# A change to a kernel

A Trainium2 kernel in raw Bass. Each change is traced through the code before it is run; then its result is given, and at the end why.

## The inputs

From the reference program:

~~~python
D_MODEL = 1024
BATCH = 1
SEQ = 512
DEPTH = 1
N_META = 16
BLOCK_Q = 128
RMS_EPS = 1e-6
FOX_HEADS = 8
FOX_HEAD_DIM = 64
FOX_WIDTH = FOX_HEADS * FOX_HEAD_DIM
FORGET_BIAS_INIT = 3.0
MLA_HEADS = 8
MLA_Q_RANK = 384
MLA_KV_RANK = 256
MLA_NOPE_DIM = 64
MLA_ROPE_DIM = 32
MLA_QK_DIM = MLA_NOPE_DIM + MLA_ROPE_DIM
MLA_V_DIM = 64
MLA_WIDTH = MLA_HEADS * MLA_V_DIM
ROPE_THETA = 10000.0
MIX_WIDTH = FOX_WIDTH + MLA_WIDTH
IN_SPLITS = [FOX_WIDTH, FOX_WIDTH, FOX_WIDTH, FOX_HEADS, MLA_Q_RANK, MLA_KV_RANK, MLA_ROPE_DIM]
IN_OFFSETS = [sum(IN_SPLITS[:i + 1]) for i in range(len(IN_SPLITS) - 1)]
IN_COLS = sum(IN_SPLITS)
N_GROUPS = 4
EXPERTS_PER_GROUP = 8
N_EXPERTS = N_GROUPS * EXPERTS_PER_GROUP
TOP_K = 2
D_EXPERT = 256
kernel_name = "hymba_fox_mla_hier_moe"
_drawn_inputs = setup_inputs
def setup_inputs(seed: int = 0) -> dict:
    key = jax.random.key(seed)
    ks = jax.random.split(key, 24)
    f32 = jnp.float32
    def nrm(k, shape, scale):
        return jax.random.normal(k, shape, f32) * scale
    def gain(k, shape):
        return 1.0 + 0.02 * jax.random.normal(k, shape, f32)
    return {
        "x": nrm(ks[0], (BATCH, SEQ, D_MODEL), 1.0),
        "meta_tokens": nrm(ks[1], (N_META, D_MODEL), 1.0),
        "g_attn": gain(ks[2], (DEPTH, D_MODEL)),
        "w_in": nrm(ks[3], (DEPTH, D_MODEL, IN_COLS), D_MODEL ** -0.5),
        "b_f": FORGET_BIAS_INIT + 0.1 * jax.random.normal(ks[4], (DEPTH, FOX_HEADS), f32),
        "g_fox_q": gain(ks[5], (DEPTH, FOX_HEAD_DIM)),
        "g_fox_k": gain(ks[6], (DEPTH, FOX_HEAD_DIM)),
        "g_q_lat": gain(ks[7], (DEPTH, MLA_Q_RANK)),
        "w_uq": nrm(ks[8], (DEPTH, MLA_Q_RANK, MLA_HEADS * MLA_QK_DIM), MLA_Q_RANK ** -0.5),
        "g_kv_lat": gain(ks[9], (DEPTH, MLA_KV_RANK)),
        "w_ukv": nrm(ks[10], (DEPTH, MLA_KV_RANK, MLA_HEADS * (MLA_NOPE_DIM + MLA_V_DIM)), MLA_KV_RANK ** -0.5),
        "g_mla_q": gain(ks[11], (DEPTH, MLA_QK_DIM)),
        "g_mla_k": gain(ks[12], (DEPTH, MLA_QK_DIM)),
        "g_fox_out": gain(ks[13], (DEPTH, FOX_WIDTH)),
        "g_mla_out": gain(ks[14], (DEPTH, MLA_WIDTH)),
        "w_o": nrm(ks[15], (DEPTH, MIX_WIDTH, D_MODEL), MIX_WIDTH ** -0.5),
        "g_ffn": gain(ks[16], (DEPTH, D_MODEL)),
        "w_group": nrm(ks[17], (DEPTH, D_MODEL, N_GROUPS), D_MODEL ** -0.5),
        "b_group": nrm(ks[18], (DEPTH, N_GROUPS), 0.01),
        "w_expert": nrm(ks[19], (DEPTH, D_MODEL, N_EXPERTS), D_MODEL ** -0.5),
        "b_expert": nrm(ks[20], (DEPTH, N_EXPERTS), 0.01),
        "w1": nrm(ks[21], (DEPTH, N_EXPERTS, D_MODEL, D_EXPERT), D_MODEL ** -0.5),
        "w3": nrm(ks[22], (DEPTH, N_EXPERTS, D_MODEL, D_EXPERT), D_MODEL ** -0.5),
        "w2": nrm(ks[23], (DEPTH, N_EXPERTS, D_EXPERT, D_MODEL), D_EXPERT ** -0.5),
    }
def setup_inputs(seed=0):
    import zlib
    import numpy as np
    out = dict(_drawn_inputs(seed))
    spreads = {}
    factors = {'g_fox_q': 2.904,
     'g_fox_k': 3.538,
     'g_q_lat': 3.333,
     'g_kv_lat': 2.785,
     'g_mla_q': 3.109,
     'g_mla_k': 3.626,
     'g_fox_out': 2.803,
     'g_mla_out': 3.446,
     'g_ffn': 3.317,
     'b_group': 6.445,
     'b_expert': 4.269}
    for name, (base, spread) in spreads.items():
        noise = np.random.default_rng([zlib.crc32(name.encode()), seed]).standard_normal(out[name].shape)
        drawn = base * np.exp(spread * noise) if base else spread * noise
        out[name] = __import__('jax').numpy.asarray(drawn.astype(out[name].dtype))
    for name, factor in factors.items():
        out[name] = (out[name] * factor).astype(out[name].dtype)
    return out
~~~

## The kernel

This version passes the check below. Parts that the changes do not touch are left out, as marked.

~~~python
from contextlib import ExitStack
import concourse.bass as bass
from concourse import mybir
F32 = mybir.dt.float32
F32R = mybir.dt.float32r
BF16 = mybir.dt.bfloat16
I32 = mybir.dt.int32
U32 = mybir.dt.uint32
ALU = mybir.AluOpType
ACT = mybir.ActivationFunctionType
X = mybir.AxisListType.X
P = 128
# ... lines 13 to 15 left out
D = 1024
SEQ = 512
META = 16
L = SEQ + META
NT = SEQ // P
MT = NT
TOKEN_TILES = [MT] + list(range(NT))
DK = D // P
H = 8
HD = 64
FOX = H * HD
FOX_AUG = HD + 4
QR = 384
KVR = 256
ROPE = 32
HALF = ROPE // 2
NOPE = 64
MQK = NOPE + ROPE
MLA_AUG = MQK + 1
MLA = H * HD
QRK = QR // P
KVRK = KVR // P
QUP = H * MQK
KVUP = H * (NOPE + HD)
# ... lines 40 to 43 left out
F = 256
FK = F // P
SLOTS = 64
RING = 6
HOLD = 4
# ... lines 49 to 51 left out
BLOCKS = {
# ... lines 53 to 63 left out
def cols(t):
    return slice(t * P, t * P + rows(t))
def key_cols(t):
    return slice(0, META) if t == MT else slice(META + t * P, META + (t + 1) * P)
def block_cols(j):
    return slice(L - P, L) if j == MT else slice(j * P, (j + 1) * P)
# ... lines 70 to 79 left out
def projection_plan():
# ... lines 81 to 84 left out
    for n, u in enumerate(units):
# ... lines 86 to 91 left out
        if 1 <= n <= len(SPREAD):
            steps.append(("spread", (SPREAD[n - 1], MT)))
# ... lines 94 to 98 left out
def build(nc, a, out, slots=SLOTS):
    units, steps, turns = projection_plan()
    unit_no = {u: n for n, u in enumerate(units)}
    turn_no = {u: n for n, u in enumerate(turns)}
    by_act = lambda u: u[0] in ("k", "q")
    by_dve = lambda u: u[0] in ("ffcq", "ckv", "cum")
    staged = [u for u in turns if u[0] not in ("x", "cum")]
    stage_no = {u: n for n, u in enumerate(staged)}
    headed = [u for u in units if u[0] in ("k", "q")]
    head_no = {u: n for n, u in enumerate(headed)}
    rooted = [("x", t) for t in TOKEN_TILES] + [u for u in units if u in headed or u in staged]
    root_no = {u: n for n, u in enumerate(rooted)}
    up_units = [("kv", t) for t in TOKEN_TILES] + [("uq", t) for t in range(NT)]
    NU = len(up_units)
    TILE_ORDER = list(reversed(range(NT)))
    LAST = NT - 1
    with ExitStack() as ctx:
        sem_names = {}
        def sem(name):
            sem_names[name] = ctx.enter_context(nc.semaphore(name))
            return sem_names[name]
        end = [ARENA]
        def place(name, shape, dt, offset):
            return nc.alloc_sbuf_tensor_at(name, shape, dt, offset=offset)
# ... lines 123 to 131 left out
        SLOT = (2 * DK * F + FK * D) * 4
        ring = region(HOLD * SLOT)
# ... lines 134 to 157 left out
        w_uq = place("w_uq", [P, QRK, QUP], F32, ring + 3 * SLOT)
        w_ukv = place("w_ukv", [P, KVRK, KVUP], F32, ring + 3 * SLOT + QRK * QUP * 4)
        past_up = ring + 3 * SLOT + QRK * QUP * 4 + KVRK * KVUP * 4
        rope_cs = place("rope_cs", [P, NT, ROPE], F32, past_up)
        rope_k = place("rope_k", [P, NT + 1, ROPE], F32, past_up + NT * ROPE * 4)
# ... lines 163 to 165 left out
        WO_A = DK // 2
# ... lines 167 to 180 left out
        mixT = place("mixT", [P, DK, SEQ], F32, r_moe)
# ... lines 182 to 186 left out
        cqT = place("cqT", [P, QRK, SEQ], F32, r_l)
        ckvT = place("ckvT", [P, KVRK, L], F32, r_l + QRK * SEQ * 4)
# ... lines 189 to 191 left out
        ysb = place("ysb", [slots, D], F32, r_l + 4096)
        w_ob = place("w_ob", [P, DK - WO_A, D], F32, ring + 3 * SLOT)
        HALF_K = DK // 2
        wo_hi = [place(f"wo_hi{b}", [P, HALF_K, D], F32R, ring + SLOT * (1 - b)) for b in range(2)]
        wo_lo = [place("wo_lo0", [P, HALF_K, D], F32R, ring + 2 * SLOT),
                 place("wo_lo1", [P, HALF_K, D], F32R, ring + 3 * SLOT)]
        mix_hi = [place(f"mix_hi{b}", [P, HALF_K, SEQ], F32R, ring + SLOT * (1 - b) + HALF_K * D * 4)
                  for b in range(2)]
        assert (DK - WO_A) * D * 4 <= QRK * QUP * 4 + KVRK * KVUP * 4
        u2T = place("u2T", [P, DK, P], F32, r_l + 4096)
        w_route = place("w_route", [P, DK, ROUTE], F32, r_l + 8192)
        zero_i = place("zero_i", [P, P], I32, r_l)
        iota_i = place("iota_i", [P, slots], I32, r_l + P * 4)
        r_p = region(9216)
        scale_x = [place(f"scale_x{j}", [P, P], F32, r_p + 3072 + 512 * j) for j in range(NT + 1)]
        sq = [place(f"sq{b}", [P, QUP], F32, r_p + 3072 * b) for b in range(2)]
        rope_g = place("rope_g", [P, H, ROPE], F32, r_p + 6144)
        rope_t = place("rope_t", [P, 4, H, HALF], F32, r_p + 7168)
        ST = H * MLA_AUG * 4
        r_s = region(2 * ST)
        probT = [place(f"probT{b}", [P, 3, 512], F32, r_p + 6144 * b) for b in range(2)]
        sums_s = [place(f"sums_s{b}", [P, SEQ], F32, ring + narrow + SEQ * 4 * b) for b in range(2)]
        assert r_p + 12288 <= r_s + 2 * ST and narrow + 2 * SEQ * 4 <= SLOT
        scrap = place("scrap", [P, D], F32, r_s)
        u2n = [place(f"u2n{b}", [P, DK, P], F32, at) for b, at in enumerate((r_s, r_l))]
        st_fox = [place(f"st_fox{b}", [P, H, FOX_AUG], F32, r_s + ST * b) for b in range(2)]
        st_lat = [place(f"st_lat{b}", [P, QRK, P], F32, r_s + ST * b) for b in range(2)]
        st_mla = [place(f"st_mla{b}", [P, H, MLA_AUG], F32, r_s + ST * b) for b in range(2)]
        part = {"v": place("part_v", [P, FOX], F32, r_l + QRK * SEQ * 4),
                "k": place("part_k", [P, FOX], F32, r_l + QRK * SEQ * 4 + FOX * 4),
# ... lines 222 to 229 stand in the diff
        ones = place("ones", [P, P], F32, r_tri + P * 4)
        tok_hot = place("tok_hot", [P, NT, 2, NE], F32, r_tri)
        causal = new("causal", [P, P], BF16)
        last_rows = new("last_rows", [P, 1])
        identb = new("identb", [P, P], BF16)
        before = new("before", [P, P], BF16)
# ... lines 236 to 240 left out
        g_ql = new("g_ql_c", [P, QRK])
        g_kvl = new("g_kvl_c", [P, KVRK])
# ... lines 243 to 245 left out
        gr_k = new("gr_k", [P, ROPE])
# ... lines 247 to 251 left out
        kr = new("kr", [P, NT + 1, ROPE])
        r_kr = region((NT + 1) * ROPE * 4)
        krr = place("krr", [P, NT + 1, ROPE], F32, r_kr)
        cums = place("cums", [P, 3, NT + 1, H], BF16, r_kr)
        kr_ss = new("kr_ss", [P, NT + 1])
        ss = [new(f"ss{b}", [P, H]) for b in range(2)]
        root = [new(f"root{b}", [P, H]) for b in range(2)]
        rinv = [new(f"rinv{b}", [P, H]) for b in range(2)]
        nmax = [new(f"nmax{b}", [P, NT]) for b in range(2)]
# ... lines 261 to 301 left out
        eps_c = new("eps_c", [P, 1])
        over = new("over", [P, 1], I32)
        assert end[0] <= 229344
        ps = ctx.enter_context(nc.psum_tensor("ps", [P, 8, 512], F32))
        def pair(b, n):
            return ps[:, b:b + 2, :].rearrange("p a n -> p (a n)")[:, 0:n]
# ... lines 308 to 311 left out
        ident_made, early_in, late_in = sem("ident_made"), sem("early_in"), sem("late_in")
# ... lines 313 to 315 left out
        wup_in, route_in = sem("wup_in"), sem("route_in")
# ... lines 317 to 327 left out
        up_done, up_squares, up_sums, up_roots = sem("up_done"), sem("up_squares"), sem("up_sums"), sem("up_roots")
        up_vals, up_staged, up_turned, up_out = sem("up_vals"), sem("up_staged"), sem("up_turned"), sem("up_out")
        narrowed, max_scored, maxed = sem("narrowed"), sem("max_scored"), sem("maxed")
        row_turned, row_out = sem("row_turned"), sem("row_out")
        scored, exped, pv_done, o_done = sem("scored"), sem("exped"), sem("pv_done"), sem("o_done")
        o_copied, sums_inv = sem("o_copied"), sem("sums_inv")
# ... lines 334 to 337 left out
        rope_in, fox_added = sem("rope_in"), sem("fox_added")
# ... lines 339 to 380 left out
        def value_heads(j):
            return vals[:, j, :, 0:3:2, :]
# ... lines 383 to 386 left out
        MAX_ORDER = [3, 2, 1, 0]
        def query_keys(i):
            return META + P * (i + 1)
        def max_scores(i):
            n = query_keys(i)
            if i == 3:
                return pair(3, n)
            bank, c0 = {2: (4, META), 1: (5, 0), 0: (5, query_keys(1))}[i]
            return ps[:, bank, c0:c0 + n]
# ... lines 396 to 401 left out
        GS = 2 * H
        ROW, OUT = 7, 6
# ... lines 404 to 409 left out
            def step(instruction):
                count[0] += 1
                instruction.then_inc(signal, 1)
                eng.wait_ge(signal, count[0])
            return step
        def turn_freed(eng, n):
# ... lines 416 to 418 left out
            if turns[n][0] == "x":
                if n == len(TOKEN_TILES) - 1:
                    eng.wait_ge(u_lo_made, 1)
            elif u[0] == "x":
                eng.wait_ge(u_lo_made, n - 1)
            elif by_act(u):
                eng.wait_ge(turn_act, sum(by_act(v) for v in turns[:n - 1]))
# ... lines 426 to 431 stand in the diff
            return ps[:, b0:b0 + 2, 0:DK // 2 * r].rearrange("p q (k n) -> p q k n", n=r)
        def halves_x(tile, j):
            return tile[:, :, key_cols(TOKEN_TILES[j])].rearrange("p (q k) n -> p q k n", q=2)
        def unit_emptied(eng, n):
            of_act = lambda u: u[0] == "v"
            if of_act(units[n]):
                eng.wait_ge(v_copied, sum(of_act(u) for u in units[:n + 1]))
            else:
                eng.wait_ge(unit_freed, sum(not of_act(u) for u in units[:n + 1]))
        block = ctx.enter_context(nc.Block())
        EARLY, LATE = 7, 8
        @block.sync
        def _(sp):
            sp.dma_start(xm[:, :], a["meta_tokens"]).then_inc(x_in[MT], 16)
# ... lines 446 to 448 left out
            for b in BLOCK_ORDER:
                c0, n = BLOCKS[b]
                if b == BLOCK_ORDER[1]:
                    sp.wait_ge(early_in, EARLY * 16)
                sp.dma_start(w_in[b][:, :, :], w_in_v[:, :, c0:c0 + n]).then_inc(win_in[b], 16)
# ... lines 454 to 458 left out
            sp.dma_start(w_uq[:, :, :], a["w_uq"][0].rearrange("(p k) n -> p k n", k=QRK)).then_inc(wup_in, 16)
            sp.dma_start(w_ukv[:, :, :], a["w_ukv"][0].rearrange("(p k) n -> p k n", k=KVRK)).then_inc(wup_in, 16)
            rope_v = a["rope"]
            sp.dma_start(rope_cs[:, :, :], rope_v[0:SEQ, :].rearrange("(t p) c -> p t c", p=P)).then_inc(rope_in, 16)
            sp.dma_start(rope_k[0:META, 0, :], rope_v[SEQ:L, :]).then_inc(rope_in, 16)
            sp.dma_start(rope_k[META:P, 0, :], rope_v[0:P - META, :]).then_inc(rope_in, 16)
            sp.dma_start(rope_k[:, 1:NT, :], rope_v[P - META:NT * P - META, :].rearrange("(t p) c -> p t c", p=P)
                         ).then_inc(rope_in, 16)
            sp.dma_start(rope_k[:, MT, :], rope_v[SEQ - P:SEQ, :]).then_inc(rope_in, 16)
            sp.dma_start(w_oa[:, :, :], w_o_v[:, 0:WO_A, :]).then_inc(wo_in[0], 16)
            sp.wait_ge(up_done, NU)
            sp.dma_start(w_ob[:, :, :], w_o_v[:, WO_A:, :]).then_inc(wo_in[1], 16)
            sp.wait_ge(up_out, NU)
# ... lines 472 to 476 left out
            sp.wait_ge(scored, 3 * GS)
            sp.wait_ge(pv_done, GS)
# ... lines 479 to 535 left out
        def _(pool):
# ... lines 537 to 540 left out
            with nc.allow_non_contiguous_dma("small vectors"):
                def early(dst, src):
                    pool.dma_start(dst, src).then_inc(early_in, 16)
                def late_const(dst, src):
                    pool.dma_start(dst, src).then_inc(late_in, 16)
# ... lines 546 to 597 left out
            def narrow_mla(n, u):
                pool.wait_ge(up_out, n + 1)
                kind, t = u
                wide, slim, c = (qT, qTb, cols(t)) if kind == "uq" else (kT, kTb, new_cols(t))
                pool.tensor_copy(slim[0:MLA_AUG, :, c], wide[0:MLA_AUG, :, c]).then_inc(narrowed, 1)
# ... lines 603 to 621 left out
            def square_chunk(c):
                group, c0 = c // (DK // 2), c // (DK // 2) * DK // 2
                pool.wait_ge(o_done, c + 1)
# ... lines 625 to 711 left out
        def _(act):
            step = stepper(act, act_step)
            def u_high(j):
                act.wait_ge(turned, j + 1)
                act.activation(halves_x(uT_hi, j), turned_x(j), ACT.Copy).then_inc(u_hi_made, 1)
# ... lines 717 to 728 left out
            for j, t in enumerate(TOKEN_TILES):
                r = rows(t)
                src = xm[:, :] if t == MT else x[:, t, :]
                act.wait_ge(x_in[t], 16)
                step(act.activation(scrap[0:r, :], src, ACT.Square, accum_out=ss[0][0:r, j:j + 1]))
                act.activation(root[0][0:r, j:j + 1], ss[0][0:r, j:j + 1], ACT.Sqrt, scale=1.0 / D,
                               bias=eps_c[0:r, :]).then_inc(roots_made, 1)
# ... lines 736 to 743 left out
            def empty_turn(u):
# ... lines 745 to 748 left out
                src = pair(4 + 2 * (n % 2), H * r)[0:FOX_AUG, :].rearrange("p (h c) -> p h c", h=H)
# ... lines 750 to 753 left out
                act.activation(dst, src, ACT.Copy, scale=gc_fox[which][:, :]).then_inc(turn_act, 1)
            def copy_part(m):
# ... lines 756 to 758 left out
                act.activation(part[b][:, 0:w], ps[:, (m + 3) % 4, 0:w], ACT.Copy).then_inc(part_copied, 1)
            for n, u in enumerate(units):
                b, t = u
                r = unit_rows(u)
                bank = ps[0:r, n % 4, :]
# ... lines 764 to 770 left out
                if b == "v":
                    if t == MT:
                        act.wait_ge(masks_made, 10)
                    act.activation(value_heads(t), bank.rearrange("p (m two c) -> p m two c", two=2, c=HD), ACT.Copy,
                                   scale=last_rows[:, :] if t == MT else 1.0).then_inc(v_copied, 1)
                elif b in ("k", "q"):
# ... lines 777 to 779 left out
                    act.activation(sq[m % 2][0:r, 0:FOX], bank, ACT.Square).then_inc(squares_made, 1)
                    act.wait_ge(sums_made, m + 1)
                    k = root_no[u]
                    act.activation(root[k % 2][0:r, :], ss[k % 2][0:r, :], ACT.Sqrt, scale=1.0 / HD,
                                   bias=eps_c[0:r, :]).then_inc(roots_made, 1)
                elif b == "ckv" or t != MT:
# ... lines 786 to 788 left out
                    w, c0 = (KVR, 0) if b == "ckv" else (QR, H)
# ... lines 790 to 794 left out
                    act.activation(root[k % 2][0:r, 0:1], ss[k % 2][0:r, 0:1], ACT.Sqrt, scale=1.0 / w,
                                   bias=eps_c[0:r, :]).then_inc(roots_made, 1)
                if u == ("ffcq", NT - 1):
# ... lines 798 to 800 left out
                    act.activation(ff_e[:, :, :], ff_e[:, :, :], ACT.Exp, scale=-1.0).then_inc(ff_exp, 1)
                    act.wait_ge(ff_exp, 1)
                    act.activation(ff_e[:, :, :], ff_e[:, :, :], ACT.Ln, bias=1.0).then_inc(ff_log, 1)
                if split_next:
                    w_high(split_next)
                if n >= 2 and by_act(units[n - 2]):
                    empty_turn(units[n - 2])
            for u in units[-2:]:
                if by_act(u):
# ... lines 810 to 816 stand in the diff
                act.wait_ge(h_made, p + 1)
                if p >= 2:
                    act.wait_ge(u2_stored[p % 2], 16 * (p // 2))
                act.activation(u2n[p % 2][:, :, :].rearrange("p k n -> p (k n)"), x[:, TILE_ORDER[p], :],
                               ACT.Square, accum_out=ss[p % 2][:, 2:3]).then_inc(h_squares, 1)
            def h_root(p):
                act.wait_ge(h_squares, p + 1)
                act.activation(root[p % 2][:, 2:3], ss[p % 2][:, 2:3], ACT.Sqrt, scale=1.0 / D,
                               bias=eps_c[:, :]).then_inc(h_rooted, 1)
            def load_root_table():
                act.activation(junk[:, 0:1], eps_c[:, :], ACT.Sqrt)
            def h_scale(p):
                act.wait_ge(h_inv, p + 1)
                act.activation(u2n[p % 2][:, :, :], x[:, TILE_ORDER[p], :].rearrange("p (n k) -> p k n", k=DK),
                               ACT.Copy, scale=rinv[p % 2][:, 2:3]).then_inc(u2_made, 1)
                act.wait_ge(u2_made, p + 1)
                i = TILE_ORDER[p]
                act.dma_start(u2_rows[i * P:(i + 1) * P, :], u2n[p % 2][:, :, :].rearrange("p k n -> p (k n)")
                              ).then_inc(u2_stored[p % 2], 16)
            def route_exps(p):
                act.wait_ge(gmax_made, p + 1)
                act.activation(gexp[:, :], lg[:, 0:NG], ACT.Exp, bias=wt[:, 0:1],
# ... lines 839 to 844 stand in the diff
                               ).then_inc(wo_hi_made, 1)
                act.wait_ge(o_done, c + 1)
                act.activation(mix_hi[c // HALF_K][:, c % HALF_K, :], mixT[:, c, :], ACT.Copy).then_inc(mix_hi_made, 1)
            def attend(ph):
                g0 = ph * H
                at = HD if ph == 0 else MQK
                def shift_row(g):
                    act.wait_ge(row_turned, g + 1)
                    act.activation(qT[at:at + 1, g % H, :], ps[0:1, ROW, :], ACT.Copy).then_inc(row_out, 1)
                def exp(g, b):
                    act.wait_ge(scored, 3 * g + b + 1)
                    if g >= 2:
                        act.wait_ge(pv_done, g - 1)
                    w = BANK_WIDTH[b]
                    act.activation(probT[g % 2][:, b, 0:w], ps[:, b, 0:w], ACT.Exp).then_inc(exped, 1)
                def copy_output(g):
                    to, by = out_rows(g), sum_rows(g)
                    act.wait_ge(pv_done, g + 1)
                    if g >= 4 and g % 2 == 0:
                        act.wait_ge(o_done, g // 2 - 1)
                    act.activation(sums_s[g // 2 % 2][to, :], ps[by, OUT, :], ACT.Copy).then_inc(o_copied, 1)
                    act.activation(mixT[to, g // 2, :], ps[to, OUT, :], ACT.Copy).then_inc(o_copied, 1)
                shift_row(g0)
                for g in range(g0, g0 + H):
                    for b in range(3):
                        exp(g, b)
                    if g + 1 < g0 + H:
# ... lines 872 to 910 stand in the diff
            act.wait_ge(o_done, DK)
            for c in range(HALF_K, DK):
                split_high(c)
            load_root_table()
            root_of_squares(1)
# ... lines 916 to 922 left out
            def copy_hidden(it, s, first=False):
# ... lines 924 to 928 left out
                act.activation(hsb[b][:, :], ps[:, 2 + b, 0:F], ACT.Copy).then_inc(hs_out, 1)
# ... lines 930 to 936 left out
            def store_rows(it, s, first=False):
# ... lines 938 to 942 left out
                act.activation(yh[b][:, :], ps[:, 6 + b, :], ACT.Copy).then_inc(y_copied, 1)
# ... lines 944 to 963 left out
            with act.If(tripped > 0):
                for b in range(2):
                    act.wait_ge(y_stored[b], 16 * NE // 2)
                with act.Fori(0, NE) as e:
                    with act.Fori(1, SEQ // slots) as c:
# ... lines 969 to 974 left out
                        act.activation(ysb[:, :], pair(4, D)[0:slots, :], ACT.Copy).then_inc(fb_y_out, 1)
        @block.vector
        def _(dve):
            step = stepper(dve, dve_step)
            dve.memset(eps_c[:, :], EPS).then_inc(eps_made, 1)
# ... lines 980 to 1029 left out
            def empty_turn(u):
# ... lines 1031 to 1034 left out
                bank = ps[:, 4 + 2 * (n % 2), :]
                if b == "cum":
                    dve.tensor_copy(cum[:, :, :], bank[:, 0:(NT + 1) * H].rearrange("p (t h) -> p t h", h=H)
                                    ).then_inc(turn_dve, 1)
                    dve.wait_ge(turn_dve, sum(by_dve(v) for v in turns[:n + 1]))
# ... lines 1040 to 1044 left out
                else:
                    dst, g, kk, c = ((cqT, g_ql, QRK, cols(t)) if b == "ffcq" else
                                     (ckvT, g_kvl, KVRK, new_cols(t)))
                    src = bank[:, 0:kk * r].rearrange("p (k n) -> p k n", k=kk)
                    if b == "ckv" and t == MT:
                        src, r = src[:, :, P - META:], META
# ... lines 1051 to 1054 left out
            for n, u in enumerate(units):
                b, t = u
                r = unit_rows(u)
                bank = ps[0:r, n % 4, :]
# ... lines 1059 to 1067 left out
                if u in stage_no:
# ... lines 1069 to 1081 left out
                    if u in head_no:
                        st = st_fox[m % 2]
# ... lines 1084 to 1093 left out
                    else:
                        kk, c0, w = (KVRK, 0, KVR) if b == "ckv" else (QRK, H, QR)
# ... lines 1096 to 1115 left out
            def split_low(c):
                b, k = c // HALF_K, c % HALF_K
                dve.wait_ge(wo_hi_made, c + 1)
                dve.scalar_tensor_tensor(out=wo_lo[b][:, k, :], in0=wo_chunk(c), scalar=g_mix[:, c:c + 1],
                                         in1=wo_hi[b][:, k, :].bitcast(F32), op0=ALU.mult, op1=ALU.subtract
                                         ).then_inc(wo_lo_made, 1)
                dve.wait_ge(mix_hi_made, c + 1)
                dve.wait_ge(sq_read, c + 1)
                dve.tensor_tensor(mix_lo[b][:, k, :], mixT[:, c, :], mix_hi[b][:, k, :].bitcast(F32), ALU.subtract
                                  ).then_inc(mix_lo_made, 1)
# ... lines 1126 to 1136 left out
            def invert_mix(group):
                dve.wait_ge(mix_rooted, group + 1)
                dve.reciprocal(mix_rinv[:, group * NT:(group + 1) * NT], mix_root[:, group * NT:(group + 1) * NT]
                               ).then_inc(mix_inv, 1)
                dve.wait_ge(mix_inv, group + 1)
            def h_inverse(p):
                dve.wait_ge(h_rooted, p + 1)
                dve.reciprocal(rinv[p % 2][:, 2:3], root[p % 2][:, 2:3]).then_inc(h_inv, 1)
# ... lines 1145 to 1187 left out
            def weigh(p):
# ... lines 1189 to 1193 left out
                step(dve.reciprocal(coef[:, i, 0:1], wt[:, 6:7]))
                step(dve.tensor_tensor(coef[:, i, 1:2], coef[:, i, 0:1], wt[:, 4:5], ALU.mult))
            def positions(p):
                i = TILE_ORDER[p]
                dve.wait_ge(ranked, p + 1)
                step(dve.tensor_tensor(rprod[:, :, :], ehots[:, i, :, :],
                                       ps[:, RANKS, 64:64 + NE].unsqueeze(1).to_broadcast([P, 2, NE]), ALU.mult))
                step(dve.tensor_reduce(ranks_all[:, i, :], rprod[:, :, :], X, ALU.add))
                for k in range(2):
                    ins = dve.tensor_scalar(slot_hot[:, i, k, :].rearrange("p (q s) -> p q s", q=2),
                                            iota_f[:, :].unsqueeze(1).to_broadcast([P, 2, slots]),
                                            ranks_all[:, i, k:k + 1], None, ALU.is_equal)
# ... lines 1206 to 1234 stand in the diff
                dve.tensor_tensor(tmp[2], a1, sin, ALU.mult)
# ... lines 1236 to 1251 stand in the diff
                                           sq[n % 2][0:r, 0:H * NOPE].rearrange("p (h c) -> p h c", h=H), X, ALU.add))
                    dve.tensor_scalar(ss[n % 2][0:r, :], ss[n % 2][0:r, :], kr_ss[0:r, t:t + 1], None, ALU.add
                                      ).then_inc(up_sums, 1)
                else:
                    dve.tensor_reduce(ss[n % 2][0:r, :], sq[n % 2][0:r, :].rearrange("p (h c) -> p h c", h=H), X,
                                      ALU.add).then_inc(up_sums, 1)
                dve.wait_ge(up_roots, n + 1)
                step(dve.reciprocal(rinv[n % 2][0:r, :], root[n % 2][0:r, :]))
                if n >= 2:
                    dve.wait_ge(up_turned, n - 1)
                dve.memset(st[:, :, MQK:MLA_AUG], 1.0 if kind == "kv" else 0.0)
                if kind == "kv":
                    kv = pair(b0, KVUP)[0:r, :].rearrange("p (h c) -> p h c", h=H)
                    dve.tensor_tensor(st[0:r, :, NOPE:MQK], krr[0:r, t, :].unsqueeze(1).to_broadcast([r, H, ROPE]),
                                      rinv[n % 2][0:r, :].unsqueeze(2).to_broadcast([r, H, ROPE]), ALU.mult)
                    dve.tensor_tensor(st[0:r, :, 0:NOPE], kv[:, :, 0:NOPE],
                                      rinv[n % 2][0:r, :].unsqueeze(2).to_broadcast([r, H, NOPE]), ALU.mult
                                      ).then_inc(up_staged, 1)
                else:
                    hh = H // 2
                    step(dve.tensor_tensor(
                        st[:, :, 0:MQK].rearrange("p (j h) c -> p j h c", j=2),
                        ps[:, b0:b0 + 2, 0:QUP // 2].rearrange("p j (h c) -> p j h c", h=hh),
                        rinv[n % 2][:, :].rearrange("p (j h) -> p j h", j=2).unsqueeze(3)
                        .to_broadcast([P, 2, hh, MQK]), ALU.mult))
                    step(dve.tensor_tensor(rope_g[:, :, :], st[:, :, NOPE:MQK],
                                           gr_q[:, :].unsqueeze(1).to_broadcast([P, H, ROPE]), ALU.mult))
                    rotate(st[:, :, NOPE:NOPE + HALF], st[:, :, NOPE + HALF:MQK], rope_g[:, :, 0:HALF],
# ... lines 1280 to 1285 stand in the diff
            split_low(HALF_K)
            add_fox(0)
            split_low(HALF_K + 1)
            split_low(HALF_K + 2)
            add_fox(1)
            split_low(HALF_K + 3)
# ... lines 1292 to 1380 left out
        def _(pe):
# ... lines 1382 to 1384 left out
            def keep_warm(bank, count):
                for _ in range(count):
                    pe.matmul(ps[:, bank, :], identb[:, :], onesb[:, :].unsqueeze(1).to_broadcast([P, 4, P]),
                              start=True, stop=True)
            def turn(u):
# ... lines 1390 to 1392 left out
                b0 = 4 + 2 * (n % 2)
# ... lines 1394 to 1405 left out
                if b == "x":
                    j = TOKEN_TILES.index(t)
                    pe.wait_ge(scale_made, j + 1)
                    src = xm[:, :] if t == MT else x[:, t, :]
                    b0 = X_BANKS[j]
                    for k in range(DK):
                        q, kk = divmod(k, DK // 2)
# ... lines 1413 to 1428 left out
            def project(u):
                n = unit_no[u]
                b, t = u
                c0, w = BLOCKS[b]
                if u == ("ffcq", MT):
                    w = H
                if b == "ffcq":
                    pe.wait_ge(u_lo_made, max(TOKEN_TILES.index(t) + 1, 3 + n // 2))
# ... lines 1437 to 1470 left out
            for what, u in steps:
# ... lines 1472 to 1477 left out
                if u == steps[-1][1] and what == "turn":
                    unit_emptied(pe, len(units) - 4)
                    keep_warm((len(units) - 4) % 4, 14)
                turn(u) if what == "turn" else project(u)
            def sum_totals(group):
# ... lines 1483 to 1489 stand in the diff
                ins.then_inc(sq_totals, 1)
            def out_project(p, group, q):
                i = TILE_ORDER[p]
                bank = WO_BANKS[p % 2]
                pe.wait_ge(wo_hi_made, (group + 1) * HALF_K)
                pe.wait_ge(mix_hi_made, (group + 1) * HALF_K)
                pe.wait_ge(wo_lo_made, (group + 1) * HALF_K)
                pe.wait_ge(mix_lo_made, (group + 1) * HALF_K)
                if group:
# ... lines 1499 to 1502 left out
                elif p >= 2:
                    pe.wait_ge(fox_added, p - 1)
                elif p == 1:
                    pe.wait_ge(exped, 3 * GS)
                else:
                    pe.wait_ge(maxed, NT * GS)
# ... lines 1509 to 1516 left out
            def turn_u2(p):
                pe.wait_ge(h_made, p + 1)
                for half in range(2):
                    if p:
                        pe.wait_ge(u2_out, 2 * p - 1 + half)
                    for k in range(DK // 2):
                        kk = half * DK // 2 + k
# ... lines 1524 to 1537 left out
            def ranks(p):
                pe.wait_ge(picks_made, p + 1)
                if p:
                    pe.wait_ge(pos_made, p)
                dst = ps[:, RANKS, 64:64 + NE]
                for s in range(p):
# ... lines 1544 to 1549 stand in the diff
                    h = g % H
                    for n, i in enumerate(MAX_ORDER):
                        if g > g0 and n in (0, 2):
                            pe.wait_ge(maxed, NT * (g - 1) + n + 2)
                        keys, to = query_keys(i), max_scores(i)
                        q = qTb[0:depth(g), h, i * P:(i + 1) * P]
                        for c0 in range(0, keys, 512):
                            c1 = min(keys, c0 + 512)
                            m0 = max(c0, keys - P)
                            pe.matmul(to[:, c0:c1], q, kTb[0:depth(g), h, c0:c1], start=True, stop=False)
                            ins = pe.matmul(to[:, m0:c1], identb[:, :],
                                            causal[:, m0 - (keys - P):c1 - (keys - P)], start=False, stop=True)
                        if n in (1, 3):
                            ins.then_inc(max_scored, 1)
                def turn_row(g):
                    pe.wait_ge(maxed, NT * (g + 1))
# ... lines 1566 to 1582 left out
                def apply(g):
                    if g > g0:
                        pe.wait_ge(o_copied, 2 * g)
                    for n, (j, b, c0) in enumerate(KEY_BLOCKS):
                        pe.wait_ge(masked, 3 * g + b + 1)
                        q0 = first_query(j)
                        ins = pe.matmul(ps[:, OUT, q0:SEQ], value(j, g % H), probT[g % 2][:, b, c0:c0 + SEQ - q0],
                                        start=(j == 0), stop=(j == 3))
                    ins.then_inc(pv_done, 1)
                score_maxes(g0)
                score_maxes(g0 + 1)
                keep_warm(OUT, 3)
                turn_row(g0)
                keep_warm(OUT, 3)
                for g in range(g0, g0 + H):
                    score(g)
                    if g + 1 < g0 + H:
# ... lines 1600 to 1606 stand in the diff
                unit_emptied(pe, n)
            pe.wait_ge(v_copied, len(TOKEN_TILES))
            pe.wait_ge(turn_act, sum(by_act(u) for u in turns))
            pe.wait_ge(turn_dve, sum(by_dve(u) for u in turns))
# ... lines 1611 to 1646 stand in the diff
            pe.wait_ge(narrowed, sum(by_act(u) for u in turns) + NU)
            attend(1)
            out_project(0, 0, 1)
            for p in range(1, NT):
                out_project(p, 0, 0)
                if p == 1:
                    sum_totals(1)
# ... lines 1654 to 1802 left out
~~~

## The check

Each version is built for the chip and then run in the instruction-level simulator with its race detector on. The run must end, and the outputs must be finite and agree with the reference within bounds. A version can fail by a data race, a semaphore race, a deadlock, NaN or inf, wrong values, a read of memory that it has not written, or a refusal by the build. The simulator fills memory that was never written with NaN and refuses most reads of bytes that still belong to an earlier tile.

## Change 1, to the kernel above

~~~diff
--- before.py
+++ after.py
@@ -222,8 +222,9 @@
                 "ckv": place("part_ckv", [P, KVR + ROPE], F32, r_p + 6144)}
         groups = place("groups", [P, P], F32, r_p + FOX * 4)
         u_ends = [place(f"u_end{b}", [P, DK, 32], F32, r_p + 7168 + 1024 * b) for b in range(2)]
-        krg = place("krg", [P, NT + 1, ROPE], F32, r_p + 6144)
-        krt = place("krt", [P, 4, NT + 1, HALF], F32, r_p + 6144 + (NT + 1) * ROPE * 4)
+        spare = ring + 2 * SLOT + WO_A * D * 4
+        krg = place("krg", [P, NT + 1, ROPE], F32, spare)
+        krt = place("krt", [P, 4, NT + 1, HALF], F32, spare + (NT + 1) * ROPE * 4)
         ident = new("ident", [P, P])
         r_tri = region(2 * P * 4)
         tri = place("tri", [P, P], F32, r_tri)
@@ -426,6 +427,7 @@
             else:
                 eng.wait_ge(turn_dve, sum(by_dve(v) for v in turns[:n - 1]))
         X_BANKS = [4, 6, 0, 2, 4]
+        UP_BANKS, UP_TURN = [4, 2, 0], 6
         def turned_x(j):
             r = rows(TOKEN_TILES[j])
             b0 = X_BANKS[j]
@@ -810,7 +812,7 @@
                     empty_turn(u)
             def root_of_squares(group):
                 act.wait_ge(sq_totals, group + 1)
-                src = ps[:, 1, 448:448 + NT] if group == 0 else ps[:, ROW, 0:NT]
+                src = ps[:, 5, 448:448 + NT] if group == 0 else ps[:, ROW, 0:NT]
                 act.activation(mix_root[:, group * NT:(group + 1) * NT], src, ACT.Sqrt, scale=1.0 / FOX,
                                bias=eps_c[:, :]).then_inc(mix_rooted, 1)
             def h_square(p):
@@ -839,6 +841,30 @@
                                accum_out=wt[:, 1:2]).then_inc(gexp_made, 1)
                 act.wait_ge(gap_made, p + 1)
                 act.activation(wt[:, 4:5], wt[:, 3:4], ACT.Exp).then_inc(gap_exp, 1)
+            def up_square(n):
+                kind, t = up_units[n]
+                b0 = UP_BANKS[n % 3]
+                act.wait_ge(up_done, n + 1)
+                if n >= 2:
+                    act.wait_ge(up_sums, n - 1)
+                if kind == "kv":
+                    kv = pair(b0, KVUP).rearrange("p (h c) -> p h c", h=H)
+                    act.activation(sq[n % 2][:, 0:H * NOPE].rearrange("p (h c) -> p h c", h=H),
+                                   kv[:, :, 0:NOPE], ACT.Square).then_inc(up_squares, 1)
+                else:
+                    act.activation(sq[n % 2][:, :].rearrange("p (j c) -> p j c", j=2),
+                                   ps[:, b0:b0 + 2, 0:QUP // 2], ACT.Square).then_inc(up_squares, 1)
+            def up_values(n):
+                kind, t = up_units[n]
+                if kind == "kv":
+                    kv = pair(UP_BANKS[n % 3], KVUP).rearrange("p (h c) -> p h c", h=H)
+                    act.activation(value_heads(t),
+                                   kv[:, :, NOPE:].rearrange("p (m two) c -> p m two c", two=2), ACT.Copy,
+                                   scale=last_rows[:, :] if t == MT else 1.0).then_inc(up_vals, 1)
+            def up_root(n):
+                act.wait_ge(up_sums, n + 1)
+                act.activation(root[n % 2][:, :], ss[n % 2][:, :], ACT.Sqrt, scale=1.0 / MQK,
+                               bias=eps_c[:, :]).then_inc(up_roots, 1)
             def split_high(c):
                 act.wait_ge(wo_in[c // HALF_K], 16)
                 act.activation(wo_hi[c // HALF_K][:, c % HALF_K, :], wo_chunk(c), ACT.Copy, scale=g_mix[:, c:c + 1]
@@ -872,39 +898,29 @@
                         shift_row(g + 1)
                     if ph == 1 and 1 <= g - g0 <= HALF_K:
                         split_high(g - g0 - 1)
+                    if g == H - 1:
+                        up_square(0)
+                        up_root(0)
                     copy_output(g)
             attend(0)
             act.wait_ge(late_in, LATE * 16)
             def empty_up(n):
                 kind, t = up_units[n]
                 act.wait_ge(up_turned, n + 1)
-                src = pair(4 + 2 * (n % 2), H * P)[0:MLA_AUG, :].rearrange("p (h c) -> p h c", h=H)
+                src = pair(UP_TURN, H * P)[0:MLA_AUG, :].rearrange("p (h c) -> p h c", h=H)
                 if t == MT:
                     src = src[:, :, P - META:]
                 which = 0 if kind == "uq" else 1
                 dst = qT[:, :, cols(t)] if kind == "uq" else kT[:, :, new_cols(t)]
                 act.activation(dst, src, ACT.Copy, scale=gc_mla[which][:, :]).then_inc(up_out, 1)
-            for n, (kind, t) in enumerate(up_units):
-                r = P
-                b0 = 2 * (n % 2)
-                act.wait_ge(up_done, n + 1)
+            up_values(0)
+            for n in range(1, NU):
+                up_square(n)
+                up_values(n)
+                up_root(n)
                 if n >= 2:
-                    act.wait_ge(up_sums, n - 1)
-                if kind == "kv":
-                    kv = pair(b0, KVUP)[0:r, :].rearrange("p (h c) -> p h c", h=H)
-                    act.activation(sq[n % 2][0:r, 0:H * NOPE].rearrange("p (h c) -> p h c", h=H),
-                                   kv[:, :, 0:NOPE], ACT.Square).then_inc(up_squares, 1)
-                    act.activation(value_heads(t),
-                                   kv[:, :, NOPE:].rearrange("p (m two) c -> p m two c", two=2), ACT.Copy,
-                                   scale=last_rows[:, :] if t == MT else 1.0).then_inc(up_vals, 1)
-                else:
-                    act.activation(sq[n % 2][0:r, :].rearrange("p (j c) -> p j c", j=2),
-                                   ps[0:r, b0:b0 + 2, 0:QUP // 2], ACT.Square).then_inc(up_squares, 1)
-                act.wait_ge(up_sums, n + 1)
-                act.activation(root[n % 2][0:r, :], ss[n % 2][0:r, :], ACT.Sqrt, scale=1.0 / MQK,
-                               bias=eps_c[0:r, :]).then_inc(up_roots, 1)
-                if n >= 1:
-                    empty_up(n - 1)
+                    empty_up(n - 2)
+            empty_up(NU - 2)
             empty_up(NU - 1)
             root_of_squares(0)
             attend(1)
@@ -1206,29 +1222,6 @@
                 ins.then_inc(hot_made, 1)
                 dve.scalar_tensor_tensor(out=pos_t[:, i, :], in0=ranks_all[:, i, :], scalar=float(NE),
                                          in1=esels[:, i, :], op0=ALU.mult, op1=ALU.add).then_inc(pos_made, 1)
-            def attend(ph):
-                g0 = ph * H
-                def row_maxes(g):
-                    for n, i in enumerate(MAX_ORDER):
-                        dve.wait_ge(max_scored, 2 * g + n // 2 + 1)
-                        dve.tensor_reduce(nmax[g % 2][:, i:i + 1], max_scores(i), X, ALU.max, negate=True
-                                          ).then_inc(maxed, 1)
-                def normalise(m):
-                    dve.wait_ge(o_copied, 4 * (m + 1))
-                    dve.reciprocal(sums_s[m % 2][:, :], sums_s[m % 2][:, :]).then_inc(sums_inv, 1)
-                    dve.wait_ge(sums_inv, m + 1)
-                    dve.tensor_tensor(mixT[:, m, :], mixT[:, m, :], sums_s[m % 2][:, :], ALU.mult
-                                      ).then_inc(o_done, 1)
-                row_maxes(g0)
-                row_maxes(g0 + 1)
-                for g in range(g0, g0 + H):
-                    if g + 2 < g0 + H:
-                        row_maxes(g + 2)
-                    if g % 2:
-                        normalise(g // 2)
-                    if ph == 1 and 1 <= g - g0 <= HALF_K:
-                        split_low(g - g0 - 1)
-            attend(0)
             def rotate(dst1, dst2, a1, a2, cos, sin, tmp):
                 dve.tensor_tensor(tmp[0], a1, cos, ALU.mult)
                 dve.tensor_tensor(tmp[1], a2, sin, ALU.mult)
@@ -1236,16 +1229,18 @@
                 step(dve.tensor_tensor(tmp[3], a2, cos, ALU.mult))
                 dve.tensor_tensor(dst1, tmp[0], tmp[1], ALU.subtract)
                 return dve.tensor_tensor(dst2, tmp[2], tmp[3], ALU.add)
-            dve.wait_ge(late_in, LATE * 16)
-            dve.wait_ge(rope_in, 5 * 16)
-            step(dve.tensor_tensor(krg[:, :, :], kr[:, :, :], gr_k[:, :].unsqueeze(1).to_broadcast([P, NT + 1, ROPE]),
-                                   ALU.mult))
-            step(rotate(krr[:, :, 0:HALF], krr[:, :, HALF:], krg[:, :, 0:HALF], krg[:, :, HALF:],
-                        rope_k[:, :, 0:HALF], rope_k[:, :, HALF:], [krt[:, j, :, :] for j in range(4)]))
-            for n, (kind, t) in enumerate(up_units):
+            def turn_rope():
+                dve.wait_ge(late_in, LATE * 16)
+                dve.wait_ge(rope_in, 5 * 16)
+                step(dve.tensor_tensor(krg[:, :, :], kr[:, :, :], gr_k[:, :].unsqueeze(1).to_broadcast([P, NT + 1, ROPE]),
+                                       ALU.mult))
+                step(rotate(krr[:, :, 0:HALF], krr[:, :, HALF:], krg[:, :, 0:HALF], krg[:, :, HALF:],
+                            rope_k[:, :, 0:HALF], rope_k[:, :, HALF:], [krt[:, j, :, :] for j in range(4)]))
+            def stage_up(n):
+                kind, t = up_units[n]
                 r = P
-                b0 = 2 * (n % 2)
-                st = st_mla[n % 2]
+                b0 = UP_BANKS[n % 3]
+                st = st_mla[(n + 1) % 2]
                 dve.wait_ge(up_squares, n + 1)
                 if kind == "kv":
                     step(dve.tensor_reduce(ss[n % 2][0:r, :],
@@ -1280,6 +1275,35 @@
                            rope_g[:, :, HALF:], rope_cs[:, t, 0:HALF].unsqueeze(1).to_broadcast([P, H, HALF]),
                            rope_cs[:, t, HALF:].unsqueeze(1).to_broadcast([P, H, HALF]),
                            [rope_t[:, j, :, :] for j in range(4)]).then_inc(up_staged, 1)
+            def attend(ph):
+                g0 = ph * H
+                def row_maxes(g):
+                    for n, i in enumerate(MAX_ORDER):
+                        dve.wait_ge(max_scored, 2 * g + n // 2 + 1)
+                        dve.tensor_reduce(nmax[g % 2][:, i:i + 1], max_scores(i), X, ALU.max, negate=True
+                                          ).then_inc(maxed, 1)
+                def normalise(m):
+                    dve.wait_ge(o_copied, 4 * (m + 1))
+                    dve.reciprocal(sums_s[m % 2][:, :], sums_s[m % 2][:, :]).then_inc(sums_inv, 1)
+                    dve.wait_ge(sums_inv, m + 1)
+                    dve.tensor_tensor(mixT[:, m, :], mixT[:, m, :], sums_s[m % 2][:, :], ALU.mult
+                                      ).then_inc(o_done, 1)
+                row_maxes(g0)
+                row_maxes(g0 + 1)
+                for g in range(g0, g0 + H):
+                    if g + 2 < g0 + H:
+                        row_maxes(g + 2)
+                    if g == 2:
+                        turn_rope()
+                    if g == H - 1:
+                        stage_up(0)
+                    if g % 2:
+                        normalise(g // 2)
+                    if ph == 1 and 1 <= g - g0 <= HALF_K:
+                        split_low(g - g0 - 1)
+            attend(0)
+            for n in range(1, NU):
+                stage_up(n)
             invert_mix(0)
             attend(1)
             step(dve.memset(lg[:, :], -3e38))
@@ -1483,7 +1507,7 @@
                 pe.wait_ge(sq_summed, group + 1)
                 if group == 1:
                     pe.wait_ge(row_out, GS)
-                bank, c0 = (1, 448) if group == 0 else (ROW, 0)
+                bank, c0 = (5, 448) if group == 0 else (ROW, 0)
                 for i in range(NT):
                     ins = pe.matmul(ps[:, bank, c0 + i:c0 + i + 1], sq_sum[:, i * P:(i + 1) * P], ones[:, 0:1],
                                     start=True, stop=True)
@@ -1544,6 +1568,22 @@
                     pe.matmul(dst, onesb[:, :], picks[:, TILE_ORDER[s], :], start=(s == 0), stop=False)
                 pe.matmul(dst, before[:, :], picks[:, TILE_ORDER[p], :], start=(p == 0), stop=True
                           ).then_inc(ranked, 1)
+            def up_project(n):
+                kind, t = up_units[n]
+                b0 = UP_BANKS[n % 3]
+                if n == 0:
+                    pe.wait_ge(wup_in, 32)
+                    pe.wait_ge(maxed, NT * H)
+                elif n >= 3:
+                    pe.wait_ge(up_staged, n - 2)
+                    pe.wait_ge(up_vals, min(n - 2, len(TOKEN_TILES)))
+                src, w, kk, nn = (ckvT, w_ukv, KVRK, KVUP // 2) if kind == "kv" else (cqT, w_uq, QRK, QUP // 2)
+                for j in range(2):
+                    for k in range(kk):
+                        ins = pe.matmul(ps[:, b0 + j, 0:nn], src[:, k, block_cols(t) if kind == "kv" else cols(t)],
+                                        w[:, k, j * nn:(j + 1) * nn],
+                                        start=(k == 0), stop=(k == kk - 1))
+                ins.then_inc(up_done, 1)
             def attend(ph):
                 g0 = ph * H
                 def score_maxes(g):
@@ -1600,7 +1640,9 @@
                         turn_row(g + 1)
                     if g + 2 < g0 + H:
                         score_maxes(g + 2)
-                    elif ph == 1 and g == GS - 2:
+                    elif g == H - 2:
+                        up_project(0)
+                    elif g == GS - 2:
                         out_project(0, 0, 0)
                     apply(g)
             for n in range(len(units) - 4, len(units)):
@@ -1611,36 +1653,27 @@
             pe.wait_ge(narrowed, sum(by_act(u) for u in turns))
             pe.wait_ge(masks_made, 15)
             attend(0)
-            pe.wait_ge(wup_in, 32)
-            pe.wait_ge(maxed, NT * H)
-            pe.wait_ge(o_copied, 2 * H)
             def turn_up(n):
                 pe.wait_ge(up_staged, n + 1)
-                if n >= 2:
-                    pe.wait_ge(up_out, n - 1)
+                if n == 0:
+                    pe.wait_ge(o_copied, 2 * H)
+                else:
+                    pe.wait_ge(up_out, n)
                 for h in range(H):
-                    ins = pe.transpose(pair(4 + 2 * (n % 2), H * P)[0:MLA_AUG, h * P:(h + 1) * P],
-                                       st_mla[n % 2][:, h, :], ident[:, :])
+                    ins = pe.transpose(pair(UP_TURN, H * P)[0:MLA_AUG, h * P:(h + 1) * P],
+                                       st_mla[(n + 1) % 2][:, h, :], ident[:, :])
                 ins.then_inc(up_turned, 1)
-            for n, (kind, t) in enumerate(up_units):
-                r = P
-                b0 = 2 * (n % 2)
-                if n >= 2:
-                    pe.wait_ge(up_staged, n - 1)
-                    pe.wait_ge(up_vals, min(n - 1, len(TOKEN_TILES)))
-                src, w, kk, nn = (ckvT, w_ukv, KVRK, KVUP // 2) if kind == "kv" else (cqT, w_uq, QRK, QUP // 2)
-                for j in range(2):
-                    for k in range(kk):
-                        ins = pe.matmul(ps[0:r, b0 + j, 0:nn], src[:, k, block_cols(t) if kind == "kv" else cols(t)],
-                                        w[:, k, j * nn:(j + 1) * nn],
-                                        start=(k == 0), stop=(k == kk - 1))
-                ins.then_inc(up_done, 1)
-                if n >= 1:
-                    turn_up(n - 1)
-            pe.wait_ge(up_out, NU - 2)
-            keep_warm(4 + 2 * ((NU - 1) % 2), 14)
-            turn_up(NU - 1)
-            sum_totals(0)
+            up_project(1)
+            for n in range(NU):
+                if n + 2 < NU:
+                    up_project(n + 2)
+                elif n == NU - 2:
+                    pe.wait_ge(up_staged, NU - 2)
+                    sum_totals(0)
+                    keep_warm(4, 4)
+                else:
+                    keep_warm(4, 8)
+                turn_up(n)
             pe.wait_ge(up_vals, len(TOKEN_TILES))
             pe.wait_ge(up_out, NU)
             pe.wait_ge(mix_rooted, 1)
~~~

### Trace

**Step 1. Hunks in order.**
- Placement: `krg` (5·32·4 = 640 B) and `krt` (4·5·16·4 = 1280 B) move from `r_p + 6144` to `spare`.
- `UP_BANKS = [4, 2, 0]` and `UP_TURN = 6` are new.
- ACT: group 0 totals are read from bank 5 columns 448:452, was bank 1.
- ACT: `up_square`, `up_values`, `up_root` are factored out. Unit 0's square and root move into `attend(0)` at g = 7. `empty_up` lags by two and reads banks 6/7.
- DVE: `turn_rope()` runs at g = 2 and `stage_up(0)` at g = 7. Staging uses `st_mla[(n + 1) % 2]`.
- PE: `up_project(0)` runs at g = 6, the rest run two ahead of `turn_up`. `sum_totals(0)` comes before `turn_up(7)`, with `keep_warm(4, ...)`.

**Step 2. Spare bytes.** SLOT = (2·8·256 + 2·1024)·4 = 24576. `spare` is slot 2 + 16384, so 8192 B remain and 1920 are used. `wo_lo0` takes exactly the first 16384. `w_in` needs 8·2216·4 = 70912 B and may reach past 65536. Does its reader finish first? DVE has passed `max_scored` waits by g = 2, and PE matmuls complete in program order after the projections. The placements of `w_oa`, `mix_lo` and the square buffers are left out. On the printed lines nothing live is there.

**Step 3. `turn_rope` inputs.** It keeps both removed waits, `late_in` and `rope_in` ≥ 80. SP issues exactly five rope DMAs before its `up_done` wait, so no cycle arises from that side. `krr` shares bytes with `cums`; the readers of `cums` are left out, and nothing printed in attention reads it. `g == 2` and `g == H - 1` are true only in phase 0.

**Step 4. `up_project(0)` at g = 6.** It writes banks 4 and 5, width 512. `score_maxes` used banks 3, 4, 5. `maxed >= 32` covers all eight heads, and DVE issues `row_maxes(7)` at g = 5, before anything that depends on this projection. `wup_in` ≥ 32 is kept. `ckvT` is covered by the `turn_dve` wait before `attend(0)`. `score(7)` then uses banks 0–2, disjoint from 4/5.

**Step 5. Does `sq[0]` overwrite live probabilities?** `sq[0]` starts at `r_p`, and `probT[0]` is `r_p`..+6144, holding head 6. ACT's iteration 6 ended in `copy_output(6)` with `pv_done >= 7`, so head 6 has been consumed. The square at g = 7 is safe.

**Step 6. Does stage 0's output hit head 7?** `probT[1]` spans `r_p + 6144`..12288. ST = 8·97·4 = 3104, `r_s = r_p + 9216`; `st_mla[1]` is `r_p + 12320`..15424, clear by 32 B. `st_mla[0]` would overlap, but stage 1 runs after `normalise(3)`, which waits `o_copied >= 16`, after `pv_done >= 8`. `rope_g` and `rope_t` are used only by later stages. The parity swap is right, and `turn_up` uses the same index.

**Step 7. Cycle at g = 7.** ACT waits `up_done` 1 (PE at g = 6), squares, then waits `up_sums` 1. DVE waits `up_squares` 1, sums, waits `up_roots` 1, stages, then normalises on `o_copied` 16. ACT's `copy_output(7)` follows its root, and its output waits need `pv_done` 8. `copy_output(6)` needed `o_done` 2, from DVE at g = 3. The chain closes.

**Step 8. Values.** `up_values(0)` writes `vals`, which phase 0's `apply` reads. It is issued after `copy_output(7)`'s `pv_done >= 8`. But may ACT read banks 4/5 together with DVE? Formerly `up_values` preceded the root, so DVE's PSUM read came after it. For n = 0, `up_root(0)` now precedes `up_values(0)`; DVE's read of `kv[:, :, 0:NOPE]` needs only `up_roots` 1, and ACT has no wait for `up_staged`. The two reads are therefore unordered. The Trainium skill's PSUM page says that even two reads by different engines on one bank and quadrant collide on the chip. Both only read, so no byte depends on their order; a detector of conflicting accesses has no write here, yet a bank check counting reads would flag it. This remains an open risk.

**Step 9. Bank reuse, n ≥ 1.** `up_project(1)` writes banks 2/3 after `apply(7)`, whose masks follow the exps; `maxed` 32 covers bank 3. `up_project(2)` takes 0/1. `up_project(3)` takes 4/5 and waits `up_staged` 1 and `up_vals` 1. Middle n = 5 (banks 0/1, held by unit 2) waits `up_staged` 3, `up_vals` 3. Last n = 8 (held by unit 5) waits `up_staged` 6, `up_vals` 5; unit 5 has no values. For n ≥ 1, ACT still issues values before the root.

**Step 10. Single turn buffer.** `turn_up(0)` waits `o_copied` 16, releasing OUT; row 7's copy came earlier on ACT. `turn_up(n)` waits `up_out` n. Trip n = 4: `empty_up(3)` is issued in ACT trip 5, which needs `up_done` 6 and `up_sums` 6. PE has issued projection 6 before this turn. DVE stage 5 sums after stage 4, which needs `up_turned` 3 only. No cycle. At the end ACT empties 0..6 in the loop, then 7 and 8, giving `up_out` 9. `st_mla` reuse waits `up_turned` n − 1, the turn of n − 2.

**Step 11. Scalars.** Stage n writes `ss[n % 2]` after DVE passed `up_roots` n − 1. `root[n % 2]` is rewritten after `up_sums` n + 1, later than the stepped reciprocal of n − 2. `up_square(n)` waits `up_sums` n − 1, freeing `sq[n % 2]`.

**Step 12. Totals.** At n = 7 PE waits `up_staged` 7; unit 6 was the last in banks 4/5. Totals land in bank 5, warm-up in bank 4. ACT reads bank 5 after `empty_up(8)`, and PE keeps `mix_rooted` 1 before `attend(1)` rewrites bank 5. `sq_summed` 1 must not depend on `up_out` 9; Pool's call order is left out, so no cycle can be shown. `normalise(3)` gives the chunks it squares before that.

**Step 13. Phase 1.** `exp(9)` overwrites `st_mla[0]` bytes; ACT waited `up_turned` 9 before. `elif g == GS - 2` still selects g = 14 only, since H − 2 = 6 never occurs there.

**Step 14. Weighing.** No unordered pair with a write, no missing writer and no cycle appears in the printed lines. The riskiest new access that writes is `stage_up(0)` beside head 7's probabilities, closed by `st = st_mla[(n + 1) % 2]` with the 32 B gap. The residual doubt is the unordered pair of reads of banks 4/5, which would be a bank conflict if reads count. The version is expected to pass, with B the likeliest failure.

Verdict before the run: it passes the check (chance of passing: 66 in 100).

### Result

The version failed with a data race.

~~~text
PsumBankConflict: PSUM bank conflict (core 0): DVE READ(ps) and the earlier Activation READ(ps) both use PSUM bank 4, partitions 0-31, and nothing orders them: the earlier instruction is Activation instruction #168 and engine DVE is only synchronized with Activation instructions through #165.
Prior Instruction I-1423 : ACT Activation wait:S[late_in]>=128 out=[dt.float32@vals_94_set+3072:[[3840, 128], [192, 4], [128, 2], [1, 64]]] in=[dt.float32@ps_set+2112:[[4096, 128], [128, 8], [1, 64]], 0, dt.float32@last_rows_160_set:[[1, 128], [1, 1]], 0] func=ActivationFunctionType.Copy  update:S[up_vals]++1
Current Instruction I-2326 : DVE TensorTensor out=[dt.float32@st_mla1_146_set:[[776, 128], [97, 8], [1, 64]]] in=[dt.float32@ps_set+2048:[[4096, 128], [128, 8], [1, 64]], dt.float32@rinv0_189_set:[[8, 128], [1, 8], [0, 64]]] op=AluOpType.mult  update:S[up_staged]++1
~~~

## Trying a fix

Step 8 found this pair. Activation #168 is `up_values(0)`, increasing `up_vals`; DVE's TensorTensor is `stage_up(0)`'s multiply, increasing `up_staged`. DVE is ordered through #165, consistent with `up_root(0)` ahead of two output copies. The repair must make ACT wait for `up_staged` 1.

~~~diff
--- before.py
+++ after.py
@@ -914,4 +914,5 @@
                 dst = qT[:, :, cols(t)] if kind == "uq" else kT[:, :, new_cols(t)]
                 act.activation(dst, src, ACT.Copy, scale=gc_mla[which][:, :]).then_inc(up_out, 1)
+            act.wait_ge(up_staged, 1)
             up_values(0)
             for n in range(1, NU):
~~~

The DVE multiply that increases `up_staged` is unit 0's last PSUM read, so ACT's value copy now follows both. DVE needs only `up_roots` 1, issued earlier, so no cycle arises; stage 1 needs a later ACT square, so counts stay safe. Units from 1 on already place values before the root. The main risk is a hidden one: `sum_totals(0)` before `turn_up(7)` may wait on Pool work whose left-out order needs `up_out` 9. Chance of passing: 80 in 100.

The patched version passed the check.

The run confirms that ordering these two reads suffices for the check, and that `sum_totals(0)` did not deadlock; nothing was run on a chip. The patch cures the fault. It gives up ACT's freedom to copy unit 0's values during stage 0. The forecast's "The repair must make ACT wait for `up_staged` 1" is too strong: the values copy could also stand before `up_root(0)`, behind a wait for `pv_done` 8, so that DVE's wait on `up_roots` covers it. That placement was not run. The forecast's "DVE needs only `up_roots` 1" is inexact: `dve.wait_ge(up_squares, n + 1)` stands there too, also increased earlier.

## Why change 1 failed

The rule is one PSUM bank and quadrant, two engines, reads included. The check applies it, and the Trainium skill's PSUM page agrees: colliding ScalarE and VectorE reads raise `PSUM_COLLISION` and mostly return wrong data. A chip would be harmed whenever the two overlap in time; whether they do here was not tested. In the passing kernel the values copy stood before the Sqrt, so DVE's wait on `up_roots` covered it.

The trace in hindsight. Step 8 went wrong. It found the exact pair and wrote that "ACT has no wait for `up_staged`", then left it as an open risk instead of a fault, on this ground: "Both only read, so no byte depends on their order; a detector of conflicting accesses has no write here". That was assumed. The PSUM page it had just cited says that such reads collide. The check's description does not name PSUM bank conflicts; the result files this one as a data race.

The printed lines sufficed to show the pair: `up_root(0)` inside `attend(0)`, `up_values(0)` after it, and in `stage_up` the last wait on ACT before the multiply, `dve.wait_ge(up_roots, n + 1)`.

Step 14 repeated the error in its weighing. It named `stage_up(0)` beside head 7's probabilities as the riskiest new access that writes, kept the pair of reads as a residual doubt, and forecast a pass, though no wait orders the pair. The patched version's pass bears out step 10 and step 12 as far as the check goes: neither the single turn buffer nor the earlier totals made a cycle.

To carry over. When a change moves one of an engine's PSUM reads past the increment that releases another engine, check that a wait still orders the two per bank and quadrant. A ScalarE read against a VectorE read counts as a conflict.
